# A change to a kernel

A Trainium2 kernel in raw Bass. Each change is traced through the code before it is run; then its result is given, and at the end why.

## The inputs

From the reference program:

~~~python
D_MODEL = 1024
BATCH = 1
SEQ = 512
DEPTH = 1
EPS = 1e-6
CHUNK = 128
SSD_INNER = D_MODEL
SSD_HEADDIM = 64
SSD_HEADS = SSD_INNER // SSD_HEADDIM
SSD_GROUPS = 2
SSD_STATE = 128
SSD_CONV = 4
SSD_CONV_DIM = SSD_INNER + 2 * SSD_GROUPS * SSD_STATE
LRU_WIDTH = D_MODEL
LRU_BLOCKS = 4
LRU_BLOCK = LRU_WIDTH // LRU_BLOCKS
LRU_CONV = 4
LRU_C = 8.0
RET_HEADS = 4
RET_QK_DIM = D_MODEL // (2 * RET_HEADS)
RET_V_DIM = D_MODEL // RET_HEADS
RET_WIDTH = RET_HEADS * RET_V_DIM
ROPE_BASE = 10000.0
FFN_DIM = 3 * D_MODEL
FFN_CONV = 3
N_BRANCHES = 3
IN_SPLITS = (SSD_INNER, SSD_CONV_DIM, SSD_HEADS, LRU_WIDTH, LRU_WIDTH,
             RET_HEADS * RET_QK_DIM, RET_HEADS * RET_QK_DIM, RET_WIDTH, RET_WIDTH,
             N_BRANCHES * D_MODEL)
IN_PROJ_DIM = sum(IN_SPLITS)
DEPTH_2 = 2
N_A_LAYERS = DEPTH_2 // 2
N_B_LAYERS = DEPTH_2 - N_A_LAYERS
D_FF = 2816
FFN_HALF = 0.5
MEM_TOKENS = 256
MEM_HEADS = 4
MEM_HEAD_DIM = 64
MEM_WIDTH = MEM_HEADS * MEM_HEAD_DIM
def setup_inputs(seed=0):
    out = dict(first_inputs(seed))
    for name, value in second_inputs(seed + 1).items():
        if name != "x":
            out[name + "_2"] = value
    return out
def setup_inputs(seed=0):
    import zlib
    import numpy as np
    out = dict(_drawn_inputs(seed))
    spreads = {}
    factors = {'ssd_conv_b': 2.708,
     'ssd_norm': 3.94,
     'lru_b_a': 8.0,
     'lru_b_i': 8.0,
     'norm_ffn': 2.726,
     'ffn_conv_b': 3.8,
     'mem_norm_g_2': 8.0,
     'g_mem_q_2': 8.0,
     'g_mem_k_2': 8.0,
     'g_q_lora_2': 8.0,
     'g_q_nope_2': 8.0,
     'g_q_rope_2': 8.0,
     'kv_norm_g_2': 8.0,
     'g_ckv_2': 8.0,
     'g_k_nope_2': 8.0,
     'g_k_rope_2': 8.0}
    for name, (base, spread) in spreads.items():
        noise = np.random.default_rng([zlib.crc32(name.encode()), seed]).standard_normal(out[name].shape)
        drawn = base * np.exp(spread * noise) if base else spread * noise
        out[name] = __import__('jax').numpy.asarray(drawn.astype(out[name].dtype))
    for name, factor in factors.items():
        out[name] = (out[name] * factor).astype(out[name].dtype)
    return out
~~~

## The kernel

This version passes the check below. Parts that the changes do not touch are left out, as marked.

~~~python
from contextlib import ExitStack
import numpy as np
import concourse.bass as bass
from concourse import mybir
F32 = mybir.dt.float32
F32R = mybir.dt.float32r
I32 = mybir.dt.int32
ALU = mybir.AluOpType
ACT = mybir.ActivationFunctionType
AX = mybir.AxisListType
P = 128
S = 512
D = 1024
DT = D // P
# ... lines 15 to 19 left out
AUX = 4
# ... lines 21 to 27 left out
MEM, MEM_HEADS, MEM_D = 256, 4, 64
MLA_HEADS, QK_DIM = 6, 192
# ... lines 30 to 48 left out
        self.n, self.t, self.s, self.panels, self.tiles, self.units = n, t, s, panels, tiles, units
def schedule():
    out, n, t, s = {}, 0, 0, 0
    for name, panels, tiles, units in STAGES:
# ... lines 53 to 55 left out
ST, PANELS = schedule()
# ... lines 57 to 76 left out
MEM1_PANEL, MEM1_TILE = (0, 1, 7, 8), (2, 3, 17, 18)
# ... lines 78 to 88 left out
    for rooted, (name, tiles, dim, cols, slots) in enumerate(SMALL_NORMS):
        n = SmallNorm()
        n.tiles, n.dim, n.cols, n.heads = tiles, dim, cols, P // dim if dim < P else 1
# ... lines 92 to 119 left out
class PairedHeads:
    def __init__(self, sems, pairs, chunks, u0, t0, keys, scale, probs, p_tok, stat, cat):
        (self.scored, self.max_ready, self.exp_done, self.prob_ready, self.pt_done, self.pt_copied, self.pv_done,
         self.pv_taken) = sems
        self.pairs, self.chunks, self.u0, self.t0, self.keys, self.scale = pairs, chunks, u0, t0, keys, scale
        self.probs, self.p_tok, self.stat, self.cat = probs, p_tok, stat, cat
# ... lines 126 to 145 left out
        self.sem, self.n, self.reg = sem, 0, None
# ... lines 147 to 156 left out
def build(nc, A, out):
    with ExitStack() as ctx:
        def sb(stack, name, shape, dt=F32):
            return stack.enter_context(nc.sbuf_tensor(name, shape, dt))
        def sem(name):
            return ctx.enter_context(nc.semaphore(name))
# ... lines 163 to 168 left out
        stage = sb(ctx, "stage", [P, 2, S])
        tmp = sb(ctx, "tmp", [P, 4, S])
        cpad = sb(ctx, "cpad", [P, 2, S + 4])
        acc = sb(ctx, "acc", [P, S])
# ... lines 173 to 178 left out
        with ExitStack() as one:
# ... lines 180 to 216 left out
            spare = sb(one, "spare", [P, 2, S])
# ... lines 218 to 222 left out
        with ExitStack() as two:
# ... lines 224 to 228 left out
            with ExitStack() as m:
                probs = sb(m, "probs", [P, 4, S])
                p_tok = sb(m, "p_tok", [P, 2, CH, S])
                qm = sb(m, "qm", [P, 2, S])
                with ExitStack() as a:
                    cat_hi = sb(a, "cat_hi", [P, DT, S], F32R)
                    cat_lo = sb(a, "cat_lo", [P, DT, S], F32R)
                    mem_x = sb(a, "mem_x", [P, DT, MEM])
                    mem_hi = sb(a, "mem_hi", [P, DT, MEM], F32R)
                    mem_lo = sb(a, "mem_lo", [P, DT, MEM], F32R)
                    mem_k = sb(a, "mem_k", [P, 2, MEM])
                    mem_v = sb(a, "mem_v", [P, 2, MEM])
# ... lines 241 to 246 stand in the diff
                    k_nope = sb(a, "k_nope", [P, MLA_HEADS, S])
                    v_mla = sb(a, "v_mla", [P, CH, MLA_HEADS * P])
                    with ExitStack() as b:
                        mem_x1 = sb(b, "mem_x1", [P, DT, MEM])
                    with ExitStack() as b:
                        q_rope = sb(b, "q_rope", [P, MLA_HEADS // 2, S])
                with ExitStack() as a:
                    mem_probs = sb(a, "mem_probs", [P, 2, S])
                    mem_p_tok = sb(a, "mem_p_tok", [P, 2, MEM // P, S])
        ps = ctx.enter_context(nc.psum_tensor("ps", [P, 8, S], F32))
# ... lines 257 to 262 stand in the diff
        grown = [grown2[:, 0], grown2[:, 1], cpad[:, 0, 4:], cpad[:, 1, 4:]]
        states = [[tmp[:, 0], tmp[:, 1]], [tmp[:, 2], tmp[:, 3]], [spare[:, 0], spare[:, 1]]]
        rope_in = [cpad[:, 0, 4:], cpad[:, 1, 4:], stage[:, 0], stage[:, 1]]
        rope2, angle, turns = cpad[:, :, 4:], ckv[:, 0], ckv[:, 1]
        ret_out = [[stage[:, 0], stage[:, 1]], [cpad[:, 0, 4:], cpad[:, 1, 4:]]]
# ... lines 268 to 275 stand in the diff
        h2_hi, h2_lo = mid_hi[:, H2:], mid_lo[:, H2:]
        class Joined:
            def __init__(self, first, last):
# ... lines 279 to 294 left out
        side_loaded = sem("side_loaded")
# ... lines 296 to 300 left out
        panel_done = sem("panel_done")
        drained = sem("drained")
# ... lines 303 to 305 left out
        acc_ready = sem("acc_ready")
# ... lines 307 to 309 left out
        h_ready = sem("h_ready")
        aux_done = sem("aux_done")
        aux_used = sem("aux_used")
# ... lines 313 to 336 left out
        ret_masked = sem("ret_masked")
        ret_done = sem("ret_done")
        lat_ready = sem("lat_ready")
# ... lines 340 to 345 stand in the diff
        def attention_sems(kind):
            return [sem(f"{kind}_scored"),
                    sem(f"{kind}_max_ready"),
# ... lines 349 to 354 left out
        mem_sems = attention_sems("mem")
        all_keys = lambda u: MEM
        mem_first = PairedHeads(mem_sems, MEM_HEADS // 2, 2, 0, 0, lambda q: MEM, MEM_D ** -0.5, probs, p_tok, 80,
                                lambda t: (cat_hi[:, CONV_T + t], cat_lo[:, CONV_T + t]))
        mla_sems = attention_sems("mla")
        mem_pairs = PairedHeads(mem_sems, MEM_HEADS // 2, 2, 2 * mem_first.steps, MEM_HEADS // 2, lambda q: MEM, MEM_D ** -0.5,
# ... lines 361 to 379 left out
        eps_col = small[:, 160:161]
        whole = [(5, 0), (6, 0), (7, 0), (6, WIDTH[1])]
        def bank(t):
            return ps[:, t % BANKS]
# ... lines 384 to 387 left out
        def vcol(name, c, i=None, step=0):
            return col(vec, VCOL[name] + c, i, step)
# ... lines 390 to 451 left out
        def _(pool):
# ... lines 453 to 466 left out
            pool.dma_start(rope_r[:], A["rope_r"]).then_inc(side_loaded, 16)
            pool.wait_ge(side_loaded, 16)
            pool.dma_start(tmp[:], A["ret_decay"]).then_inc(side_loaded, 16)
            pool.wait_ge(side_loaded, 32)
# ... lines 471 to 475 left out
            pool.dma_start(mem_x[:], A["mem"]).then_inc(side_loaded, 16)
            pool.wait_ge(side_loaded, 48)
            pool.dma_start(krope[:, 0].bitcast(I32), A["positions"].to_broadcast([P, S])).then_inc(side_loaded, 16)
            pool.wait_ge(side_loaded, 64)
# ... lines 480 to 483 left out
            pool.dma_start(mem_x1[:], A["mem"]).then_inc(side_loaded, 16)
            pool.wait_ge(side_loaded, 80)
            split_run("mla")
        @block.tensor
        def _(pe):
# ... lines 489 to 594 left out
            def memory_sum(value):
                pe.wait_ge(acc_ready, value)
                nc.tensor.matmul(aux_tile()[:, 0:MEM], ONES, acc[:, 0:MEM], start=True, stop=True).then_inc(aux_done, 1)
# ... lines 598 to 654 left out
            st, conv0 = ST["lru"], 0
# ... lines 656 to 675 left out
            def br1_tiles(first, last):
                st = ST["br1"]
                for j in range(first, last):
                    tile_part(st.n + j, st.t + j, br_hi, br_lo, 0, 1, KB,
                              ready=(posted, lambda k: ST["lru"].s + k + 1) if j == 0 else None)
# ... lines 681 to 702 left out
            pe.wait_ge(aux_used, turned)
# ... lines 704 to 764 left out
            pe.wait_ge(aux_used, aux[0])
# ... lines 766 to 786 left out
            for half in range(2):
                for part in range(4):
                    n = st.n + 4 * half + part
                    pe.wait_ge(lo_of(n), split_count(n))
                    for c in range(CH):
# ... lines 792 to 794 left out
                        for k in range(2):
                            cols = slice(S * k, S * k + S)
# ... lines 797 to 801 left out
                    mm.then_inc(panel_done, 1)
# ... lines 803 to 807 left out
            pe.wait_ge(aux_used, aux[0])
# ... lines 809 to 853 left out
            gemm("f1_in", h_hi, h_lo, new_x("wo"), after_first=late_sum)
            gemm("f1_out", mid1_hi, mid1_lo, (posted, lambda k: ST["f1_in"].s + k + 1), F1)
# ... lines 856 to 863 stand in the diff
                mm.then_inc(aux_done, 1)
            ffn("s0a", new_x("f1_out"), True)
            def conv_part(st, j, ready=None, middle=None):
                tile_part(st.n + j, st.t + j, h_hi, h_lo, 0, 1, KB, ready=ready, between=(KB // 2, middle) if middle else None)
            for j in range(6):
                conv_part(ST["conv0"], j, new_x("s0a_out") if j == 0 else None)
# ... lines 870 to 873 left out
            memory_sum(5)
            for j in range(3):
                conv_part(ST["conv1"], j)
            hs[0] += DT
            for j in range(4):
                tile_part(ST["mem0"].n + j, ST["mem0"].t + j, mem_hi, mem_lo, 0, 1, KB, ready=(h_ready, h_tile), cols=MEM)
# ... lines 880 to 886 stand in the diff
                if k:
                    pe.wait_ge(mem_first.exp_done, mem_first.count(k - 1, 1))
                else:
                    pe.wait_ge(aux_used, aux[0])
                memory_scores(mem_first, mem_k, k, FIRST_SCORES)
# ... lines 892 to 933 left out
            for g in range(3):
# ... lines 935 to 941 left out
                mm.then_inc(panel_done, 1)
# ... lines 943 to 948 left out
            def v_turned_tiles(first):
                for hd in range(first, first + 2):
                    t = st.t + V_TILE[hd]
                    bank_free(t)
                    pe.wait_ge(drained, ST["ukv"].t + 2 * hd + 2)
# ... lines 954 to 956 left out
            def mem1_gemm(j):
                tile_part(st.n + MEM1_PANEL[j], st.t + MEM1_TILE[j], mem1_hi, mem1_lo, 0, 1, KB, ready=(h_ready, h_tile),
                          cols=MEM)
            def uq_gemm(g):
# ... lines 961 to 968 left out
                mm.then_inc(panel_done, 1)
# ... lines 970 to 1036 left out
            def pair_values(at_step):
                a, k = STEPS[at_step]
                if a is mem_pairs and a.ends_pair(k):
                    memory_values_of(a, mem_v1, k, out_bank(a.pair(k)))
# ... lines 1041 to 1052 stand in the diff
            assert (last_norms - 4) % 4 == TURNED[0] - AUX
            pe.wait_ge(aux_used, last_norms - 2)
            for at_step, (a, k) in enumerate(STEPS):
                if at_step == 2:
                    pe.wait_ge(aux_used, last_norms)
# ... lines 1058 to 1067 left out
        def _(act):
            norms, aux = [0], [0]
            def split(n, i=None, step=0):
                if n >= PANELS:
                    return
                r = n % RAW
                act.wait_ge(w_loaded[r], at(16 * (n // RAW + 1), i, 4 * step))
                if n >= HL:
                    act.wait_ge(panel_done, at(n - HL + 1, i, step))
                nc.scalar.activation(w_hi[:, n % HL], raw[:, r], ACT.Copy).then_inc(hi_ready, 1)
            def drain(n, t, dst, i=None, step=0, tstep=0, func=ACT.Copy, rows=slice(0, P), cols=S, bias=0.0, scale=1.0, src=None):
                act.wait_ge(panel_done, at(n + 1, i, step))
                src = bank(t) if src is None else src
                nc.scalar.activation(dst, src[rows, 0:cols], func, bias=bias, scale=scale).then_inc(drained, 1)
# ... lines 1082 to 1085 left out
            def gemm(name, dst, func=ACT.Copy, parts=1, groups=None):
                st = ST[name]
                def body(i, o):
                    for b in range(4):
# ... lines 1090 to 1092 left out
                        if n < PANELS - 1 or i is not None:
                            drain(n, st.t + 4 * o + b, dst(4 * o + b, i), i, 4 * parts, 4, func)
# ... lines 1095 to 1107 left out
            def root(dim=D, cols=S, dst=rstd):
                act.wait_ge(ss_done, norms[0] + 1)
                nc.scalar.activation(dst[:, 0:cols], ps[:, AUX, 0:cols], ACT.Sqrt, bias=eps_col, scale=1.0 / dim)\
                    .then_inc(rms_done, 1)
                norms[0] += 1
            def round_squares(r, *tiles):
                for j, tile in enumerate(tiles):
                    nc.scalar.activation(square_slot[square_of(r, j)], tile, ACT.Square).then_inc(act_squared, 1)
            def round_root(r):
                aux[0] += 1
                act.wait_ge(aux_done, aux[0])
                nc.scalar.activation(rows_rstd[r % 2], ps[0:96, AUX + (aux[0] - 1) % 4], ACT.Sqrt, bias=eps_col[0:96],
                                     scale=1.0 / (P if by_head(r) else 64)).then_inc(rows_rooted, 1)
            def roots(*names):
                for name in names:
                    n = NORM[name]
                    aux[0] += 1
# ... lines 1125 to 1134 stand in the diff
                act.wait_ge(a.max_ready, a.count(k, side))
                if 2 * k + side >= slots:
                    act.wait_ge(a.pt_done, a.count(k, side) - slots)
                for e in range(a.chunks):
                    ins = nc.scalar.activation(a.prob(k, side)[:, w * e:w * e + w], src[:, w * e:w * e + w], ACT.Exp,
                                               bias=small[:, a.columns(k, side, 0, e)], scale=a.scale,
                                               accum_out=small[:, a.columns(k, side, 1, e)])
                ins.then_inc(a.exp_done, 1)
            def copy_turned(a, k, side, src):
                w = a.width(k)
                act.wait_ge(a.pt_done, a.count(k, side))
                nc.scalar.activation(a.p_tok[:, side, 0:w // P, a.queries(k)],
                                     src[:, 0:a.chunks * w].rearrange("p (c n) -> p c n", n=P * a.chunks), ACT.Copy)\
                    .then_inc(a.pt_copied, 1)
            act.wait_ge(w_loaded[0], 16)
            nc.scalar.activation(w_hi[:, 0, 0:HEAD], raw[:, 0, 0:HEAD], ACT.Copy).then_inc(head_hi, 1)
            act.wait_ge(gain_loaded, 16)
            for k in range(DT):
                act.wait_ge(x_loaded[k // 2], 16)
                nc.scalar.activation(u_hi[:, k], x[:, k], ACT.Copy, scale=vcol("norm_mix", k)).then_inc(u_cast, 1)
                if k == 0:
                    nc.scalar.activation(w_hi[:, 0, HEAD:], raw[:, 0, HEAD:], ACT.Copy).then_inc(hi_ready, 1)
            split(1)
            for k in range(DT):
                if k == DT // 2:
                    split(2)
                nc.scalar.activation(x_squares[k], x[:, k], ACT.Square).then_inc(act_squared, 1)
# ... lines 1162 to 1164 left out
            nc.scalar.activation(small[0:16, 8:9], vcol("ssd_a_log", 0)[0:16], ACT.Exp).then_inc(sp_exp, 1)
# ... lines 1166 to 1170 left out
            for j in range(DT):
# ... lines 1172 to 1174 left out
                nc.scalar.activation(xb_hi[:, j], xb[:, j], ACT.Copy).then_inc(xb_cast, 1)
                if j == DT - 1:
                    split(st.n + j + 1)
                if j == 1:
                    act.wait_ge(drained, st.t)
                if j:
                    drain(st.n + j - 1, st.t + j - 1, sg[:, j - 1], func=ACT.Sigmoid)
            drain(st.n + DT - 1, st.t + DT - 1, sg[:, DT - 1], func=ACT.Sigmoid)
# ... lines 1183 to 1186 left out
            for b in range(LRU_BLOCKS):
                n, t = st.n + 3 * b, st.t + 6 * b
                split(n + 2)
                for m in range(2):
# ... lines 1191 to 1193 left out
                    for g in range(2):
                        drain(n, t + 2 * m + g, tmp[:, m + 2 * g], func=ACT.Tanh, bias=half_bias[g][:, j:j + 1], scale=0.5,
                              src=lru_bank(b, 2 * m + g))
                    act.wait_ge(drained, t + 2 * m + 1)
                    nc.scalar.activation((acc, rstd)[m][:], tmp[:, m], ACT.Exp, bias=neg_rate[:, j:j + 1],
                                         scale=neg_rate[:, j:j + 1])
                    nc.scalar.activation(tmp[:, m], tmp[:, m], ACT.Tanh, bias=half_rate[:, j:j + 1],
                                         scale=half_rate[:, j:j + 1]).then_inc(lru_gate, 1)
                split(n + 3)
                for m in range(2):
                    act.wait_ge(lru_gate, 4 * b + m + 1)
                    nc.scalar.activation(spare[:, m], tmp[:, m], ACT.Sqrt, scale=0.25).then_inc(lru_gate, 1)
                for j in range(2):
                    drain(n + 1 + j, t + 4 + j, stage_slot(st.s + 2 * b + j), func=ACT.Gelu_apprx_tanh,
# ... lines 1208 to 1216 left out
            def xbc_body(i, o):
                for b in range(4):
                    c = 4 * o + b
                    split(st.n + c + 2, i, 4)
                    drain(st.n + c, st.t + c, pad_of(c, i), i, 4, 4)
# ... lines 1222 to 1228 left out
            drain(n, t, decay[0:16, 0], func=ACT.Identity, rows=slice(0, 16), bias=vcol("ssd_dt_bias", 0)[0:16])
# ... lines 1230 to 1233 left out
            for j in range(DT):
                if j:
                    split(st.n + j + 1)
                drain(st.n + j, st.t + j, stage_slot(st.s + j))
# ... lines 1238 to 1240 left out
            act.wait_ge(aux_used, aux[0] - DT)
            nc.scalar.activation(tok[:, 2:4], tok[:, 2:4], ACT.Exp).then_inc(tail_done, 1)
            act.wait_ge(posted, ST["br1"].s + DT)
            def gate_out(j):
                drain(st.n + j, st.t + (j if j < 2 else 2 * j - 1), sg[:, j])
            def pair_out(p):
                dst = stage_slot(st.s + p)
                act.wait_ge(y_done, 2 * p + 2)
                nc.scalar.activation(dst, bank(st.t + (2 + 2 * p if p < DT - 2 else DT + p)), ACT.Copy).then_inc(drained, 1)
            gate_out(0)
            for hd in range(SSD_HEADS):
# ... lines 1252 to 1254 left out
                for c in range(CH):
                    ins = nc.scalar.activation(decay[:, hd % 4, P * c:P * c + P], spread_bank(hd)[:, P * c:P * c + P], ACT.Relu,
                                               bias=acs_tok[:, 16 * c + hd:16 * c + hd + 1], scale=-1.0)
                ins.then_inc(fall_ready, 1)
                act.wait_ge(fall_ready, hd + 1)
                nc.scalar.activation(decay[:, hd % 4], decay[:, hd % 4], ACT.Exp, scale=-1.0).then_inc(decay_done, 1)
# ... lines 1261 to 1277 left out
            act.wait_ge(drained, st.t + st.tiles)
            st = ST["v"]
            def v_drains(half, first, last):
                for c in range(first, last):
                    if c < CH - 1:
                        act.wait_ge(v_done, 3 * half + c + 1)
                    else:
                        act.wait_ge(panel_done, st.n + 4 * half + 4)
                    nc.scalar.activation(v_tok[:, c, S * half:S * half + S], bank(st.t + 4 * half + c), ACT.Copy)\
                        .then_inc(drained, 1)
            def branch_gate(half):
                tiles = sg[:, 4 * half:4 * half + 4]
                nc.scalar.activation(tiles, tiles, ACT.Sigmoid).then_inc(gate0_ready, 1)
# ... lines 1291 to 1305 left out
            for j in range(DT):
# ... lines 1307 to 1311 left out
                drain(st.n + j, st.t + j, rope_in[j % 4])
            st = ST["ret"]
            def g_drain(j):
                k = st.n + g_panel(j)
                split(k + 1)
                drain(k, st.t + g_tile(j), sgl[:, j], func=ACT.Silu)
            def gate2_drain(c):
                k = st.n + gate2_panel(c)
                split(k + 1)
                drain(k, st.t + gate2_tile(c), qk[:, c // 2 + 4 * (c % 2)], func=ACT.Sigmoid)
            def ret_drains(hd):
# ... lines 1323 to 1325 left out
                for j in range(2):
                    act.wait_ge(ret_done, 2 * hd + j + 1)
                    nc.scalar.activation(ret_out[hd % 2][j], bank(st.t + ret_tile(hd, j)), ACT.Copy).then_inc(drained, 1)
# ... lines 1329 to 1363 left out
            def silus(name, first=None):
                gates(name, ACT.Silu, lambda c, i: act.wait_ge(drained, at(ST[name].t + 2 * c + 1, i, 4)), first)
# ... lines 1366 to 1368 left out
            def two_roots():
                act.wait_ge(ms_ready, 1)
                nc.scalar.activation(spare[:, 1], spare[:, 1], ACT.Sqrt).then_inc(rms_done, 1)
# ... lines 1372 to 1374 left out
            ffn("s0a", two_roots)
            for n in range(ST["conv0"].n, ST["mem0"].n):
# ... lines 1377 to 1392 stand in the diff
                split(ST["conv"].n + j + 1)
                if j == 1:
# ... lines 1395 to 1420 left out
            aux[0] += 1
            st = ST["ukv"]
# ... lines 1423 to 1428 stand in the diff
                    round_squares(1, *(k_nope[:, hd] for hd in range(3)))
                for m in range(4):
                    hd = 2 * g + m // 2
                    drain(st.n + g, st.t + 4 * g + m, (q_nope if m % 2 else k_nope)[:, hd])
            st = ST["uq"]
            def v_copies(first):
                for hd in range(first, first + 2):
                    act.wait_ge(v_turned, hd + 1)
                    nc.scalar.activation(v_mla[:, :, P * hd:P * hd + P],
                                         bank(st.t + V_TILE[hd]).rearrange("p (c n) -> p c n", n=P), ACT.Copy)\
                        .then_inc(drained, 1)
            def uq_drain(g):
                n = st.n + UQ_PANEL[g]
                split(n + 1)
                if g == 1:
                    act.wait_ge(h_ready, 5 * DT)
                for k in range(2 * g, min(2 * g + 2, 9)):
                    drain(n, st.t + UQ_TILE[k], q_rope[:, k - 2] if 2 <= k < 5 else q_nope[:, k if k < 2 else k - 3])
            def mem1_drain(j):
                n = st.n + MEM1_PANEL[j]
                split(n + 1)
                drain(n, st.t + MEM1_TILE[j], mem_k1[:, j] if j < 2 else mem_vt1[:, j - 2], cols=MEM)
            def drained_up_to(tile):
                act.wait_ge(drained, st.t + tile + 1)
            round_root(1)
            aux[0] += 3
            act.wait_ge(drained, st.t)
            round_squares(2, *(k_nope[:, hd] for hd in range(3, 6)))
# ... lines 1457 to 1463 stand in the diff
            uq_drain(0)
            v_copies(2)
# ... lines 1466 to 1469 left out
            drained_up_to(UQ_TILE[3])
            uq_drain(2)
            drained_up_to(UQ_TILE[4])
            round_squares(4, *(q_rope[:, j] for j in range(3)))
            uq_drain(4)
            drained_up_to(UQ_TILE[5])
# ... lines 1476 to 1479 left out
            drained_up_to(UQ_TILE[7])
# ... lines 1481 to 1498 left out
        def _(dve):
# ... lines 1500 to 1502 left out
            def done(ins):
                steps.up(ins)
                dve.wait_ge(dve_step, steps.value())
            def split(n, i=None, step=0):
                if n >= PANELS or split_by_pool(n):
                    return
                dve.wait_ge(hi_ready, at(n + 1, i, step))
                v.tensor_tensor(w_lo[:, n % HL], raw[:, n % RAW], w_hi[:, n % HL].bitcast(F32), ALU.subtract)\
                    .then_inc(lo_ready, 1)
            def halves(hi, lo, src, sem=None):
                done(v.tensor_copy(hi, src))
                ins = v.tensor_tensor(lo, src, hi.bitcast(F32), ALU.subtract)
                if sem is None:
                    done(ins)
                else:
                    ins.then_inc(sem, 1)
            def drained_tile(t, i=None, step=0):
                dve.wait_ge(drained, at(t + 1, i, step))
            def x_gemm(name, post, nsteps, parts=1, groups=None):
                st = ST[name]
                split(st.n + 1)
                def body(i, o):
                    for b in range(4):
# ... lines 1526 to 1530 left out
                        else:
                            dve.wait_ge(panel_done, PANELS)
# ... lines 1533 to 1552 left out
            def square_sum(src, final, cols=S, scratch=None):
                sq = (tmp[:, 3] if scratch is None else scratch)[:, 0:cols]
                done(v.tensor_tensor(sq, src, src, ALU.mult))
                ins = v.tensor_tensor(acc[:, 0:cols], acc[:, 0:cols], sq, ALU.add)
                if final is None:
                    done(ins)
                else:
                    ins.then_inc(final, 1)
            def clear_acc():
                done(v.memset(acc[:], 0.0))
# ... lines 1563 to 1566 left out
            def scaled(n, t, dst, i=None, step=0, scale=rstd[:]):
                dve.wait_ge(panel_done, at(n + 1, i, step))
                v.tensor_tensor(dst, bank(t), scale, ALU.mult).then_inc(drained, 1)
            def times_gain(hi, lo, src, gain, sem):
# ... lines 1571 to 1609 left out
            def squares(name, *tiles):
                n = NORM[name]
                for j, tile in enumerate(tiles):
                    v.tensor_tensor(tmp[:, n.slots[j], 0:n.cols], tile, tile, ALU.mult).then_inc(sq_ready, 1)
            def reciprocals(*names):
                for name in names:
# ... lines 1616 to 1618 left out
                    v.reciprocal(small[:, n.stats], small[:, n.stats]).then_inc(aux_used, 1)
# ... lines 1620 to 1641 left out
            def attended(a, tile, src):
                dve.wait_ge(a.pv_done, a.t0 + tile + 1)
                hi, lo = a.cat(tile)
# ... lines 1645 to 1705 left out
            drained_to = [acc[:], cpad[:, 0, 4:], cpad[:, 1, 4:], stage[:, 0], stage[:, 1], spare[:, 0], spare[:, 1], tmp[:, 0]]
# ... lines 1707 to 1896 left out
            def rope_first(i):
                a, b, dst = rope_in[2 * i % 4], rope_in[2 * i % 4 + 1], 4 * (i % 2) + 2 * (i // 2)
                dve.wait_ge(drained, ST["qk"].t + 2 * i + 2)
# ... lines 1900 to 1915 left out
            dve.wait_ge(side_loaded, 32)
# ... lines 1917 to 1931 left out
            def ret_squares(hd):
# ... lines 1933 to 1936 left out
                dve.wait_ge(acc_ready, hd + 1)
# ... lines 1938 to 2000 left out
            def unnormed(c, i):
# ... lines 2002 to 2007 left out
                v.tensor_tensor(spare[:, 0], spare[:, 0], z, ALU.add).then_inc(tile_squared, 1)
# ... lines 2009 to 2022 left out
            def last_normed(c, i):
                xt = pick(x, c, i, 4)
                done(v.scalar_tensor_tensor(out=xt, in0=xt, scalar=vcol("norm_final", c, i, 4), in1=rstd[:],
                                            op0=ALU.mult, op1=ALU.mult))
            def swiglu(name, first=None, scale=rstd[:], behind=None, cut=None):
# ... lines 2028 to 2032 left out
                repeat(dve, name, 4, two_halves(name, lambda n, t, c, g, i: scaled(n, t, g, i, 4, scale), mid,
                                                first, scale, behind), (steps, 4), first is not None, cut)
            def ffn(name, gain, first=reciprocal_root, scale=rstd[:], behind=None, cut=None, old=None):
# ... lines 2036 to 2058 stand in the diff
                              src[:, 0:MEM].rearrange("p (c n) -> p c n", n=P)).then_inc(aux_used, 1)
            def memory_gain(which, l):
                return [vcol(f"g_mem_{which}_2", l)]
            ffn("s0a", gain2(0, 1), two_roots, spare[:, 1], last_root, old=last_normed)
            gc, conv = tmp[:, 0], tmp[:, 1]
            def conv_part(st, j, part, head):
                p = 3 * (j - head) + part
                if p or st is not ST["conv0"]:
                    split(st.n + p + 1)
                if part == 0:
                    scaled(st.n + p, st.t + p, gc)
                    return
                scaled(st.n + p, st.t + p, stage[:, part - 1])
                drained_tile(st.t + p)
                if part == 1:
                    done(v.tensor_tensor(cpad[:, j % 2, 4:], gc, stage[:, 0], ALU.mult))
                    convolve(conv, cpad[:, j % 2], 3, lambda k, c, i, s: vcol("conv_w_2", CONV_T * k + c, i, s), None,
                             j, None, 0, None, 2)
                else:
                    done(v.tensor_tensor(conv, conv, stage[:, 1], ALU.mult))
                    halves(cat_hi[:, j], cat_lo[:, j], conv, posted)
            st = ST["conv0"]
# ... lines 2081 to 2110 stand in the diff
                        maxima(mem_first, j - 2, side, FIRST_SCORES[side])
                    for side in range(2):
                        probabilities(mem_first, j - 2, side)
                if j == 6:
                    attended(mem_first, 0, FIRST_OUT)
                conv_part(st, 3 + j // 3, j % 3, 3)
            attended(mem_first, 1, FIRST_OUT)
            clear_acc()
# ... lines 2119 to 2132 left out
            def rotary_tables(c):
                if c == 0:
                    dve.wait_ge(side_loaded, 64)
# ... lines 2136 to 2160 left out
            small_norm("ckv", [ckv[:, 0], ckv[:, 1]], [vcol("g_ckv_2", 0), vcol("g_ckv_2", 1)])
            small_norm("krope", [krope[:, 0]], [vcol("g_k_rope_2", 0)])
            small_results()
            for k in range(2):
                halves(lat_hi[:, k], lat_lo[:, k], ckv[:, k], lat_ready if k else None)
# ... lines 2166 to 2169 left out
            scaled(st.n + 3, st.t + 3, qm[:, 0])
            split(st.n + 5)
            reciprocals("cq")
# ... lines 2173 to 2180 stand in the diff
                halves(cq_hi[:, k], cq_lo[:, k], cq[:, k], lat_ready if k == 2 else None)
            def turn(tile):
                turned = aux_tile()
                done(v.tensor_tensor(turned, turned, rope2[:, 1], ALU.mult))
# ... lines 2185 to 2192 stand in the diff
            round_reciprocal(3)
            round_norms(*memory_gain("q", 1), qm[:, 0], qm[:, 1])
            round_norms(*memory_gain("k", 1), mem_k1_whole)
            dve.wait_ge(sin_done, 1)
            turn(krope[:, 0])
            round_reciprocal(4)
            round_norms(gr, *(q_rope[:, j] for j in range(3)))
# ... lines 2200 to 2205 stand in the diff
            def pair_outs(at_step):
# ... lines 2207 to 2217 stand in the diff
                    if at_step + 1 < len(STEPS):
                        pair_max(at_step + 1, side)
                if at_step < 2:
# ... lines 2221 to 2224 left out
            clear_acc()
# ... lines 2226 to 2238 left out
def wide(w, to=P):
# ... lines 2240 to 2242 left out
def weight_stream(I):
# ... lines 2244 to 2268 left out
    uq = I["w_uq_2"].reshape(-1, MLA_HEADS, QK_DIM)
    uq = np.concatenate([uq[:, :2, :P].reshape(-1, 2 * P), uq[:, :, P:].reshape(-1, MLA_HEADS * 64),
# ... lines 2271 to 2286 left out
    uq = [blocks_of([blk(uq, k, c) for c in range(2 * g, min(2 * g + 2, 9)) for k in range(3)]) for g in range(5)]
# ... lines 2288 to 2309 left out
def kernel(**inputs):
    from concourse import bacc
    from concourse.bass_utils import run_bass_kernel_spmd
    I = {k: np.asarray(a) for k, a in inputs.items()}
# ... lines 2314 to 2321 left out
    tiles = lambda a: a.reshape(a.shape[-2], DT, P).transpose(2, 1, 0)
# ... lines 2323 to 2333 left out
~~~

## The check

Each version is built for the chip and then run in the instruction-level simulator with its race detector on. The run must end, and the outputs must be finite and agree with the reference within bounds. A version can fail by a data race, a semaphore race, a deadlock, NaN or inf, wrong values, a read of memory that it has not written, or a refusal by the build. The simulator fills memory that was never written with NaN and refuses most reads of bytes that still belong to an earlier tile.

## Change 1, to the kernel above

~~~diff
--- before.py
+++ after.py
@@ -241,6 +241,7 @@
                     mem_vt = sb(a, "mem_vt", [P, 2, MEM])
                 with ExitStack() as a:
                     cq = sb(a, "cq", [P, 3, S])
+                    mem_k1 = sb(a, "mem_k1", [P, 2, MEM])
                     lat_hi = sb(a, "lat_hi", [P, 2, S], F32R)
                     lat_lo = sb(a, "lat_lo", [P, 2, S], F32R)
                     q_nope = sb(a, "q_nope", [P, MLA_HEADS, S])
@@ -257,6 +258,7 @@
         square_slot = [tmp[:, j] for j in range(4)] + [stage[:, j] for j in range(2)] + [acc[:]]
         rows_rstd = [ckv[0:96, j] for j in range(2)]
         u_hi, u_lo = br_hi, br_lo
+        mem_squares = probs[:].rearrange("p a (b n) -> p (a b) n", n=MEM)
         half_rate, neg_rate, half_bias = small[:, 0:8], small[:, 64:72], (small[:, 48:56], small[:, 56:64])
         acs = acc[0:SSD_HEADS]
         dt_tok, acs_tok, tail, whole_chunk = (tok[:, k] for k in range(4))
@@ -268,8 +270,9 @@
         x_squares = [tmp[:, k] for k in range(4)] + [stage[:, k] for k in range(2)] + [acc[:], spare[:, 0]]
         by_token = lambda ap: ap.rearrange("p a (b n) -> p (a b) n", n=MEM)
         mem1_hi, mem1_lo = by_token(h_hi[:, 4:8]), by_token(h_lo[:, 4:8])
-        mem_k1, mem_v1 = (spare[:, j].rearrange("p (a n) -> p a n", n=MEM) for j in range(2))
-        mem_k_whole, mem_k1_whole = mem_k[:].rearrange("p a n -> p (a n)"), spare[:, 0]
+        mem_v1 = spare[:, 1].rearrange("p (a n) -> p a n", n=MEM)
+        mem_k_whole, mem_k1_whole = (k[:].rearrange("p a n -> p (a n)") for k in (mem_k, mem_k1))
+        mem_root = spare[:, 0, 0:MEM]
         mem_vt1 = rstd[:].rearrange("p (a n) -> p a n", n=MEM)
         cq_hi, cq_lo = h_hi[:, 0:3], h_lo[:, 0:3]
         H2 = F2 - DT
@@ -340,6 +343,9 @@
         sin_in = sem("sin_in")
         sin_done = sem("sin_done")
         rows_rooted = sem("rows_rooted")
+        mem_squared = sem("mem_squared")
+        mem_cast = sem("mem_cast")
+        mem_scaled = sem("mem_scaled")
         mem_rms = sem("mem_rms")
         act_squared = sem("act_squared")
         v_turned = sem("v_turned")
@@ -856,8 +862,8 @@
             def ffn(name, ready, two=False, h=(h_hi, h_lo), mid=(mid_hi, mid_lo)):
                 gemm(name + "_in", *h, ready, after_first=lambda: late_sum(two))
                 gemm(name + "_out", *mid, (posted, lambda k: ST[name + "_in"].s + k + 1), F2)
-            def memory_turned(drained_to, v_in, j):
-                pe.wait_ge(drained, drained_to)
+            def memory_turned(v_in, j, ready):
+                pe.wait_ge(*ready)
                 dst = aux_tile()
                 for c in range(MEM // P):
                     mm = nc.tensor.transpose(dst[:, P * c:P * c + P], v_in[:, j, P * c:P * c + P], IDENT)
@@ -880,7 +886,7 @@
             conv_part(ST["conv"], 0)
             round_sums(0)
             for j in range(2):
-                memory_turned(ST["mem0"].t + 3 + j, mem_vt, j)
+                memory_turned(mem_vt, j, (drained, ST["mem0"].t + 3 + j))
             conv_part(ST["conv"], 1)
             round_spread(0)
             def first_scores(k):
@@ -1041,12 +1047,12 @@
                 elif a.ends_pair(k):
                     mla_values_of(k)
             pe.wait_ge(drained, ST["wo1"].t)
-            memory_turned(st.t + MEM1_TILE[2] + 1, mem_vt1, 0)
             normalised(3)
             pair_scores(0)
             pair_scores(1)
             round_spread(6)
-            memory_turned(st.t + MEM1_TILE[3] + 1, mem_vt1, 1)
+            for j in range(2):
+                memory_turned(mem_vt1, j, (mem_scaled, 3 + j))
             for j in range(1, MLA_HEADS // 2):
                 turn(q_rope[:, j])
             last_norms = aux[0]
@@ -1125,10 +1131,14 @@
                     act.wait_ge(aux_done, aux[0])
                     nc.scalar.activation(small[:, n.stats], ps[:, AUX + (aux[0] - 1) % 4, 0:n.stats.stop - n.stats.start],
                                          ACT.Sqrt, bias=eps_col, scale=1.0 / n.dim).then_inc(small_rms, 1)
-            def memory_root(r):
+            def memory_hi(l, mem, hi):
+                for k in range(DT):
+                    nc.scalar.activation(hi[:, k], mem[:, k], ACT.Copy, scale=vcol("mem_norm_g_2", 8 * l + k))\
+                        .then_inc(mem_cast, 1)
+            def memory_root():
                 aux[0] += 1
                 act.wait_ge(aux_done, aux[0])
-                nc.scalar.activation(r[:, 0:MEM], ps[:, AUX + (aux[0] - 1) % 4, 0:MEM], ACT.Sqrt, bias=eps_col,
+                nc.scalar.activation(mem_root, ps[:, AUX + (aux[0] - 1) % 4, 0:MEM], ACT.Sqrt, bias=eps_col,
                                      scale=1.0 / D).then_inc(mem_rms, 1)
             def exponentials(a, k, side, src):
                 w, slots = a.width(k), a.probs.shape[1]
@@ -1377,16 +1387,15 @@
                 split(n + 1)
                 if n == ST["conv0"].n:
                     root()
+                if n == ST["conv0"].n + 2:
+                    act.wait_ge(side_loaded, 48)
+                    nc.scalar.activation(mem_squares, mem_x[:], ACT.Square).then_inc(mem_squared, 1)
+                if n == ST["conv0"].n + 3:
+                    memory_hi(0, mem_x, mem_hi)
                 if n == ST["conv1"].n:
-                    memory_root(spare[:, 0])
-            def memory(l, k, v_in):
-                st = ST[f"mem{l}"]
-                for j in range(4):
-                    split(st.n + j + 1)
-                    if j == 0:
-                        act.wait_ge(drained, st.t)
-                    drain(st.n + j, st.t + j, k[:, j] if j < 2 else v_in[:, j - 2], cols=MEM)
-            memory(0, mem_k, mem_vt)
+                    memory_root()
+            for j in range(4):
+                split(ST["mem0"].n + j + 1)
             act.wait_ge(drained, ST["mem0"].t + 2)
             round_squares(0, qm[:, 0], qm[:, 1], mem_k_whole)
             for j in range(ST["conv"].panels):
@@ -1423,6 +1432,9 @@
             for g in range(3):
                 split(st.n + g + 1)
                 if g == 0:
+                    act.wait_ge(side_loaded, 80)
+                    act.wait_ge(panel_done, st.n)
+                    memory_hi(1, mem_x1, mem1_hi)
                     act.wait_ge(drained, st.t)
                 if g == 2:
                     act.wait_ge(drained, st.t + 7)
@@ -1457,7 +1469,7 @@
             v_copies(0)
             mem1_drain(0)
             mem1_drain(1)
-            drained_up_to(MEM1_TILE[1])
+            act.wait_ge(mem_scaled, 2)
             round_squares(3, qm[:, 0], qm[:, 1], mem_k1_whole)
             round_root(2)
             aux[0] += 3
@@ -2036,23 +2048,28 @@
                 swiglu(name + "_in", first, scale, behind, cut)
                 clear_acc()
                 x_gemm(name + "_out", residual(0.5, name + "_out", gain, old=old), (3 if gain else 0) + bool(old), parts=3)
-            def memory_squares(loaded, mem, summed):
-                clear_acc()
-                dve.wait_ge(side_loaded, loaded)
-                for k in range(DT):
-                    square_sum(mem[:, k], acc_ready if k == DT - 1 else None, MEM, stage[:, 0])
-                dve.wait_ge(acc_ready, summed)
-            def memory_rms(r):
+            def memory_sum():
+                dve.wait_ge(mem_squared, 1)
+                v.tensor_reduce(acc[:, 0:MEM], mem_squares.rearrange("p k n -> p n k"), AX.X, ALU.add).then_inc(acc_ready, 1)
+            def memory_rms():
                 aux[0] += 1
                 dve.wait_ge(mem_rms, 1)
-                v.reciprocal(r[:, 0:MEM], r[:, 0:MEM]).then_inc(aux_used, 1)
+                v.reciprocal(mem_root, mem_root).then_inc(aux_used, 1)
                 dve.wait_ge(aux_used, aux[0])
-            def memory_input(l, mem, r, hi, lo, tiles):
+            def memory_lo(l, mem, hi, lo, tiles):
                 for k in tiles:
-                    h = acc[:, MEM * (k % 2):MEM * (k % 2) + MEM]
-                    done(v.scalar_tensor_tensor(out=h, in0=mem[:, k], scalar=vcol("mem_norm_g_2", 8 * l + k),
-                                                in1=r[:, 0:MEM], op0=ALU.mult, op1=ALU.mult))
-                    halves(hi[:, k], lo[:, k], h, h_ready)
+                    dve.wait_ge(mem_cast, 8 * l + k + 1)
+                    v.scalar_tensor_tensor(out=lo[:, k], in0=mem[:, k], scalar=vcol("mem_norm_g_2", 8 * l + k),
+                                           in1=hi[:, k].bitcast(F32), op0=ALU.mult, op1=ALU.subtract).then_inc(h_ready, 1)
+            def memory_drain(j):
+                st = ST["mem0"]
+                dve.wait_ge(panel_done, st.n + j + 1)
+                dst = mem_k[:, j] if j < 2 else mem_vt[:, j - 2]
+                v.tensor_tensor(dst, bank(st.t + j)[:, 0:MEM], mem_root, ALU.mult).then_inc(drained, 1)
+            def memory_scaled(j):
+                dve.wait_ge(drained, ST["uq"].t + MEM1_TILE[j] + 1)
+                tile = mem_k1[:, j] if j < 2 else mem_vt1[:, j - 2]
+                v.tensor_tensor(tile, tile, mem_root, ALU.mult).then_inc(mem_scaled, 1)
             def memory_values(v_by_token, j):
                 src = aux_tile()
                 v.tensor_copy(v_by_token[:, :, P * j:P * j + P],
@@ -2081,30 +2098,31 @@
             reciprocal_root()
             for part in range(3):
                 conv_part(st, 0, part, 0)
-            memory_squares(48, mem_x, 5)
+            memory_sum()
             for part in range(3):
                 conv_part(st, 1, part, 0)
-            r = spare[:, 0]
             for j in range(2):
                 split(ST["qm0"].n + j + 1)
                 scaled(ST["qm0"].n + j, ST["qm0"].t + j, qm[:, j])
-            memory_rms(r)
-            memory_input(0, mem_x, r, mem_hi, mem_lo, range(0, 4))
+            memory_rms()
+            memory_lo(0, mem_x, mem_hi, mem_lo, range(0, 4))
             conv_part(ST["conv1"], 2, 0, 2)
-            memory_input(0, mem_x, r, mem_hi, mem_lo, range(4, 8))
+            memory_lo(0, mem_x, mem_hi, mem_lo, range(4, 8))
             conv_part(ST["conv1"], 2, 1, 2)
             split(ST["mem0"].n + 1)
             conv_part(ST["conv1"], 2, 2, 2)
+            memory_drain(0)
             for j in range(1, 4):
                 split(ST["mem0"].n + j + 1)
+                memory_drain(j)
             st = ST["conv"]
             conv_part(st, 3, 0, 3)
             round_reciprocal(0)
             for j in range(2):
                 memory_values(mem_v, j)
-            conv_part(st, 3, 1, 3)
             round_norms(*memory_gain("q", 0), qm[:, 0], qm[:, 1])
             round_norms(*memory_gain("k", 0), mem_k_whole)
+            conv_part(st, 3, 1, 3)
             for j in range(2, 9):
                 if j < 6:
                     for side in range(2):
@@ -2173,8 +2191,7 @@
             scaled(st.n + 4, st.t + 4, qm[:, 1])
             split(ST["ukv"].n + 1)
             dve.wait_ge(panel_done, st.n + 5)
-            dve.wait_ge(side_loaded, 80)
-            memory_input(1, mem_x1, spare[:, 0], mem1_hi, mem1_lo, range(0, 4))
+            memory_lo(1, mem_x1, mem1_hi, mem1_lo, range(0, 4))
             small_norm("cq", [cq[:, k] for k in range(3)], [vcol("g_q_lora_2", k) for k in range(3)])
             small_results()
             for k in range(3):
@@ -2185,8 +2202,10 @@
                 done(v.tensor_tensor(tile, tile, rope2[:, 0], ALU.mult))
                 v.tensor_tensor(tile, tile, turned, ALU.add).then_inc(aux_used, 1)
             gk, gq, gr = vcol("g_k_nope_2", 0), vcol("g_q_nope_2", 0), vcol("g_q_rope_2", 0)
-            memory_input(1, mem_x1, spare[:, 0], mem1_hi, mem1_lo, range(4, 8))
+            memory_lo(1, mem_x1, mem1_hi, mem1_lo, range(4, 8))
             round_reciprocal(1)
+            for j in range(2):
+                memory_scaled(j)
             round_norms(gk, *(k_nope[:, hd] for hd in range(3)))
             round_reciprocal(2)
             round_norms(gk, *(k_nope[:, hd] for hd in range(3, 6)))
@@ -2200,6 +2219,7 @@
             round_reciprocal(5)
             turn(q_rope[:, 0])
             round_norms(gq, *(q_nope[:, hd] for hd in range(3)))
+            memory_scaled(2)
             round_reciprocal(6)
             def pair_max(at_step, side):
                 maxima(*STEPS[at_step], side, score_bank(at_step, side))
@@ -2207,11 +2227,12 @@
                 a, k = STEPS[at_step]
                 for tile in out_tiles(a, k) if a.ends_pair(k) else ():
                     attended(a, tile, out_bank(tile))
-            memory_values(mem_v1, 0)
             pair_max(0, 0)
             pair_max(0, 1)
+            memory_scaled(3)
             round_norms(gq, *(q_nope[:, hd] for hd in range(3, 6)))
-            memory_values(mem_v1, 1)
+            for j in range(2):
+                memory_values(mem_v1, j)
             for at_step in range(len(STEPS)):
                 for side in range(2):
                     probabilities(*STEPS[at_step], side)
~~~

### Trace

1. Hunks in order.
 - `mem_k1` becomes its own [P,2,MEM] tensor between `cq` and `lat_hi`.
 - `mem_squares` is a view of `probs`.
 - `mem_root = spare[:, 0, 0:MEM]`; `mem_v1` stays in `spare[:, 1]`.
 - New semaphores are `mem_squared`, `mem_cast` and `mem_scaled`.
 - PE: `memory_turned` takes its wait as an argument; the layer 1 turns move behind `round_spread(6)`.
 - ScalarE: squares and `memory_hi` are added; `memory_root` loses its argument; the `mem0` drains leave; a wait on `mem_scaled` 2 is added.
 - VectorE: one `tensor_reduce`, `memory_lo`, `memory_drain` and `memory_scaled` are added; `conv_part(st, 3, 1, 3)` moves behind two `round_norms`.

2. Algebra. The old input was mem·g·r, split in halves. The new one is mem·g, with r applied to the product. r depends on the token only, the token is the free column of `bank(...)[:, 0:MEM]`, and `mem_root` holds it on every partition. `lo = mem*g - hi` matches `hi = Copy(scale*mem)`. K and V are linear in the input, so values agree.

3. Square sum. ScalarE waits `side_loaded` 48 and writes 8·256 floats into `probs` (4·512 = 2048). `root()` at `conv0.n` comes earlier on ScalarE, so s0a is over. `"p k n -> p n k"` with `AX.X` sums 8 tiles in F32. The reduce takes the fifth `acc_ready` slot in place of the last `square_sum`, and PE still waits 5. Does dropping `clear_acc()` matter? The reduce overwrites columns 0:256 and PE reads `acc[:, 0:MEM]` only. Exponentials write `probs` after ScalarE's `memory_root`, which waits `aux_done`, which follows PE's `acc_ready` wait. Closed.

4. Halves, layer 0. `mem_cast` has ScalarE as its only incrementer, with values 1..8. `memory_lo` waits k+1 and increments `h_ready` once per tile, as before. `hi.bitcast(F32)` is used as in `halves`. VectorE's read of `mem_x` is ordered through `mem_cast`.

5. Drains of `mem0`. `memory_drain(0)` waits `panel_done` mem0.n+1, with lo panels mem0.n and mem0.n+1 handled by then. Trip 1 splits n+2 and drains tile 1; trip 3 splits n+4 and drains tile 3. Conv1's drains before are VectorE's too, so `drained` rises in tile order without the removed `act.wait_ge(drained, st.t)`. ScalarE's wait mem0.t+2 covers `mem_k`; PE's mem0.t+3+j covers `mem_vt[:, j]`. `mem_root` was made reciprocal behind `dve.wait_ge(mem_rms, 1)`, and `dve.wait_ge(aux_used, aux[0])` stands between it and the drains. Closed.

6. Moved `conv_part(st, 3, 1, 3)`. Could PE need its split before `round_spread(0)`? PE runs `conv_part(ST["conv"], 1)`, whose lo half is made by GpSimd (`split_by_pool`), not by the moved part. Its bank held mem0 tile 1, already drained. Panel n+2 is first needed after the spread. `gc` stays in `tmp[:, 0]` across `round_norms`; that body is left out, so scratch use there cannot be read.

7. Layer 1 halves. `memory_hi(1, ...)` writes `h_hi[:, 4:8]` after `act.wait_ge(panel_done, st.n)`, so every earlier panel has finished reading h. `cq_hi` is `h_hi[:, 0:3]`, disjoint. `q_rope` aliases `mem_x1`; its first drain (g = 1) waits `h_ready` 5·DT, which follows `mem_cast` 16 and the lo writes. Closed.

8. Scaling of layer 1. `memory_scaled(0)`, `(1)` wait `drained` uq.t+3 and uq.t+4; ScalarE then waits `mem_scaled` 2. Is there a cycle? VectorE now stalls before `round_norms` of round 1. ScalarE's `mem1_drain(1)` needs PE panel 1. `round_root(2)` already stood behind tile 3, so `round_spread(2)` is later on PE. `round_sums(2)` reuses a slot freed by `round_reciprocal(1)`, issued before the stall. The printed lines show no cycle; PE's own list there is left out. `memory_scaled(2)` waits tile 17 and needs nothing of `round_reciprocal(6)`, because `round_spread(6)` follows `pe.wait_ge(drained, ST["wo1"].t)`.

9. Aux order at the end. PE: spread 6 (three tiles), turn 0, turn 1, then two `turn` tiles. VectorE: `round_norms` of three, `memory_values` 0 and 1, then turns. The orders agree. The total is unchanged, so the assert on `last_norms` holds and `last_norms - 2` still names the second memory turn. `mem_scaled` 3 and 4 precede the transposes. `memory_scaled(3)` stands behind `pair_max(0, 1)`, whose scores PE issues earlier. No cycle.

10. Addresses in the sub-stack, in KiB. First `a`: cat_hi 0-16, cat_lo 16-32, mem_x 32-40, mem_hi 40-48, mem_lo 48-56, mem_k 56-58, mem_v 58-60, mem_vt 60-62. Second `a` now: cq 0-6, mem_k1 6-8, lat_hi 8-12, lat_lo 12-16, q_nope 16-28, k_nope 28-40, v_mla 40-52, mem_x1 52-60. The peak stays 62, so space is not at risk. `mem_x1` used to end at 58 and now also covers `mem_v`. Is its load behind the last read of `mem_v`? The pool lines in front of that load are left out; a wait for the end of the first attention would cover both.

11. Third `a`: mem_probs 0-4, mem_p_tok 4-12. So `mem_k1` (6-8) lies under `mem_p_tok[:, 0, 1, :]`. With w = 256 and 256 queries a step, `copy_turned` at k = 0, side 0 writes 6-7, which is `mem_k1[:, 0]`; its last readers are the scores of steps 0 and 1. `pair_scores(0)` and `(1)` stand directly behind `normalised(3)`, the memory round, which suggests memory steps first. Both are issued before the loop and PE completes matmuls in order, so `pt_done` of step 0 follows them. At k = 1 the copy writes 7-8, `mem_k1[:, 1]`, read by the scores of steps 2 and 3. With scores two steps ahead, and if all memory steps come first, step 3 is scored in trip 1. If that comes before trip 1's transposes, `pt_done` orders the copy behind it; if not, there is a race. The loop body is left out.

12. `mem_root` must live until `memory_scaled(3)`. The old code kept r and then K in `spare[:, 0]` through the memory scores, so no other user fits in between.

13. Weighing. No printed line makes a fault certain. The riskiest accesses are `mem_k1` under `mem_p_tok` and `mem_x1` over `mem_v`. The first closes by `act.wait_ge(a.pt_done, a.count(k, side))` if scores run ahead of transposes; the second rests on the unseen pool wait. If either fails, a data race would be met first. The forecast is a pass with moderate confidence.

Verdict before the run: it passes the check (chance of passing: 60 in 100).

### Result

The version read memory that it had not written, or went out of bounds.

~~~text
RuntimeError: Attempt to read data for sbuf tensor mem_k1 (id: 69) accessed memory that's potentially conflicting with
  - mem_p_tok (line 160, 
~~~

## Trying a fix

Step 11 found it: the refused read of `mem_k1` (id 69) meets `mem_p_tok`; the message is cut after "line 160". The repair needs bytes outside 0-12 KiB. Behind `mem_x1`, at 58-60, also returns `mem_x1` to 50-58, off `mem_v`, removing step 10's risk.

~~~diff
--- before.py
+++ after.py
@@ -242,5 +242,4 @@
                 with ExitStack() as a:
                     cq = sb(a, "cq", [P, 3, S])
-                    mem_k1 = sb(a, "mem_k1", [P, 2, MEM])
                     lat_hi = sb(a, "lat_hi", [P, 2, S], F32R)
                     lat_lo = sb(a, "lat_lo", [P, 2, S], F32R)
@@ -250,4 +249,5 @@
                     with ExitStack() as b:
                         mem_x1 = sb(b, "mem_x1", [P, DT, MEM])
+                        mem_k1 = sb(b, "mem_k1", [P, 2, MEM])
                     with ExitStack() as b:
                         q_rope = sb(b, "q_rope", [P, MLA_HEADS // 2, S])
~~~

`mem_probs` and `mem_p_tok` end at 12 KiB and `q_rope` at 56, so neither touches `mem_k1` at 58-60. It now lies over `mem_v`, but `mem1_drain` writes it only after `panel_done` of the uq stage, behind PE's reads of `mem_v` in the first attention. The peak stays 62 KiB. A second fault hidden by the refusal, in the later waits or in `spare`, remains possible but less likely than a pass. Chance of passing: 83 in 100.

The patched version passed the check.

The run agrees with the count by which 58-60 KiB is clear of `mem_p_tok` and `mem_probs`; a chip run was not made. The patch cures the fault: `mem_k1` has bytes of its own while it is in use, with no wait added and nothing of the change given up. It also puts `mem_x1` back at 50-58. That move was not run alone, so the pass does not prove that 52-60 was unsafe.

## Why change 1 failed

The deciding rule is in the check's description: most reads of bytes that still belong to an earlier tile are refused. K of layer 1 has to live until the last memory score. Before the change it stood in `spare[:, 0]`, a tensor of stack `one`. The lines that fix its offset are left out, but the kernel passed the check with K there. A chip would likely be harmed too (not run): the code puts probabilities physically over keys that are still to be read.

The trace in hindsight. Step 11 found the right overlap, `mem_k1` at 6-8 under `mem_p_tok[:, 0, 1, :]`, and then let it go. It took memory steps to come first, and held that `pt_done` would order the copy behind the keys' readers if scores run ahead of transposes. Step 13 repeated this and forecast a pass with that condition still open.

The wait `act.wait_ge(a.pt_done, a.count(k, side))` puts a copy behind the transposes of its own step. It does not by itself put the copy behind the scores of later steps. Only `pair_scores(0)` and `pair_scores(1)` are printed ahead of the loop. By the trace's own count, steps 2 and 3 read `mem_k1[:, 1]`, and the copy of step 1 writes 7-8. The lifetime of K thus crosses writes of `mem_p_tok`, and nothing printed closes that. The order of `STEPS` and the loop body are left out, so the text cannot say which copy met which score; the message shows only that a read of `mem_k1` met bytes of `mem_p_tok`.

Step 13 also expected a data race. The check refused the read as one of another tile's bytes.

The second suspicion, `mem_x1` at 52-60 over `mem_v` at 58-60, is gone from the patched version, where `mem_x1` ends at 58. The refused read came in the second attention, behind that load and with no report of it, so it was likely no fault. `mem_k1` now takes the bytes of `mem_v`, but its first write comes in the uq stage, behind the first attention.

To carry over. When a tensor moves into a nested stack that is freed and reused, add up the offsets of the stack that follows. For each overlap, compare the tensor's last read of the shared bytes with the newcomer's first write to them; a wait that covers only the same step's reads does not protect reads of later steps.
